# Reordered loads and vector work, and split waits for the high and low weight products, in the seven-product feed-forward stages

A Trainium2 kernel in raw Bass, reviewed for correctness before it was run.

## The reference

~~~python
import jax, jax.numpy as jnp
from jax import lax
import numpy as np
import math
D_MODEL = 1024
BATCH = 1
SEQ = 256
DEPTH = 1
GRID_W = 64
CTX_LEN = 256
N_MIXERS = 2
CONV_WIDTH = 3
GLA_HEADS = 4
GLA_DK_TOT = D_MODEL // 2
GLA_DV_TOT = D_MODEL
GLA_DK = GLA_DK_TOT // GLA_HEADS
GLA_DV = GLA_DV_TOT // GLA_HEADS
GLA_GATE_RANK = 16
GLA_TAU = 16.0
GLA_CHUNK = 64
D_FF = -(-8 * D_MODEL // (3 * 256)) * 256
N_ADA = 6
EPS = 1e-6
def rmsnorm(x, g):
    xf = x.astype(jnp.float32)
    y = xf * lax.rsqrt(jnp.mean(xf * xf, axis=-1, keepdims=True) + EPS)
    return (y * g.astype(jnp.float32)).astype(x.dtype)
def ada_terms(cond, w, b):
    return jnp.split(jax.nn.silu(cond) @ w + b, N_ADA, axis=-1)
def modulate(h, shift, scale):
    return h * (1.0 + scale) + shift
def conv3_seq(u, w):
    up = jnp.pad(u, ((0, 0), (1, 1), (0, 0)))
    return w[0] * up[:, :-2] + w[1] * up[:, 1:-1] + w[2] * up[:, 2:]
def conv3_grid(u, w):
    B, L, C = u.shape
    rows = L // GRID_W
    return conv3_seq(u.reshape(B * rows, GRID_W, C), w).reshape(B, L, C)
def short_conv_mixer(h, w_in, conv_w, w_out, on_grid):
    gate_b, gate_c, hv = jnp.split(h @ w_in, 3, axis=-1)
    u = gate_c * hv
    conv = conv3_grid(u, conv_w) if on_grid else conv3_seq(u, conv_w)
    return (gate_b * conv) @ w_out
def gla_project(h, w_in, b_r, w_a1, w_a2, b_a):
    B, L, _ = h.shape
    q, k, v, r = jnp.split(h @ w_in, [GLA_DK_TOT, 2 * GLA_DK_TOT, 2 * GLA_DK_TOT + GLA_DV_TOT], axis=-1)
    def heads(t, d):
        return t.reshape(B, L, GLA_HEADS, d).transpose(0, 2, 1, 3).astype(jnp.float32)
    q = heads(q, GLA_DK) * (GLA_DK ** -0.5)
    k = heads(k, GLA_DK)
    v = heads(v, GLA_DV)
    logit = jnp.einsum('zblr,zrk->zblk', jnp.einsum('bld,zdr->zblr', h, w_a1), w_a2) + b_a[:, None, None, :]
    la = jax.nn.log_sigmoid(logit.astype(jnp.float32)) / GLA_TAU
    la = la.reshape(2, B, L, GLA_HEADS, GLA_DK).transpose(0, 1, 3, 2, 4)
    return q, k, v, r + b_r, la
def gla_chunked(q, k, v, la, s0, with_output):
    B, H, T, dk = q.shape
    dv = v.shape[-1]
    n = T // GLA_CHUNK
    q = q.reshape(B, H, n, GLA_CHUNK, dk)
    k = k.reshape(B, H, n, GLA_CHUNK, dk)
    v = v.reshape(B, H, n, GLA_CHUNK, dv)
    b = jnp.cumsum(la.reshape(B, H, n, GLA_CHUNK, dk), axis=3)
    b_last = b[:, :, :, -1]
    k_dec = k * jnp.exp(b_last[:, :, :, None] - b)
    u = jnp.einsum('bhnsd,bhnse->bhnde', k_dec, v)
    def step(state, inp):
        decay, u_n = inp
        return decay[..., None] * state + u_n, state
    s_final, s_prev = lax.scan(step, s0, (jnp.moveaxis(jnp.exp(b_last), 2, 0), jnp.moveaxis(u, 2, 0)))
    if not with_output:
        return None, s_final
    s_prev = jnp.moveaxis(s_prev, 0, 2)
    q_dec = q * jnp.exp(b)
    o_inter = jnp.einsum('bhncd,bhnde->bhnce', q_dec, s_prev)
    scores = jnp.einsum('bhncd,bhnsd->bhncs', q_dec, k * jnp.exp(-b))
    mask = jnp.tril(jnp.ones((GLA_CHUNK, GLA_CHUNK), dtype=bool))
    scores = jnp.where(mask, scores, 0.0)
    o_intra = jnp.einsum('bhncs,bhnse->bhnce', scores, v)
    return (o_inter + o_intra).reshape(B, H, T, dv), s_final
def gla_output(o, r, norm_g, w_out, dtype):
    B, H, T, dv = o.shape
    o = rmsnorm(o.transpose(0, 2, 1, 3), norm_g).reshape(B, T, H * dv).astype(dtype)
    return (o * jax.nn.silu(r)) @ w_out
def gla_mixer(hl, hc, w_in, b_r, w_a1, w_a2, b_a, norm_g, w_out, ctx_out):
    ql, kl, vl, rl, la_l = gla_project(hl, w_in, b_r, w_a1, w_a2, b_a)
    qc, kc, vc, rc, la_c = gla_project(hc, w_in, b_r, w_a1, w_a2, b_a)
    flip = lambda t: jnp.flip(t, axis=2)
    s0 = jnp.zeros((hl.shape[0], GLA_HEADS, GLA_DK, GLA_DV), jnp.float32)
    o_cf, s_cf = gla_chunked(qc, kc, vc, la_c[0], s0, ctx_out)
    o_cb, s_cb = gla_chunked(flip(qc), flip(kc), flip(vc), flip(la_c[1]), s0, ctx_out)
    o_lf, _ = gla_chunked(ql, kl, vl, la_l[0], s_cf, True)
    o_lb, _ = gla_chunked(flip(ql), flip(kl), flip(vl), flip(la_l[1]), s_cb, True)
    yl = gla_output(o_lf + flip(o_lb), rl, norm_g, w_out, hl.dtype)
    yc = gla_output(o_cf + flip(o_cb), rc, norm_g, w_out, hc.dtype) if ctx_out else None
    return yl, yc
def swiglu(h, w_in, w_out):
    gate, up = jnp.split(h @ w_in, 2, axis=-1)
    return (jax.nn.silu(gate) * up) @ w_out
def first_inputs(seed: int = 0) -> dict:
    key = jax.random.key(seed)
    ks = jax.random.split(key, 24)
    n_conv = (DEPTH + N_MIXERS - 1) // N_MIXERS
    n_gla = DEPTH // N_MIXERS
    nrm = lambda k, shape, s: jax.random.normal(k, shape, jnp.float32) * s
    d = D_MODEL
    return {
        "x": nrm(ks[0], (BATCH, SEQ, d), 1.0),
        "c": nrm(ks[1], (BATCH, d), 1.0),
        "ctx": nrm(ks[2], (BATCH, CTX_LEN, d), 1.0),
        "c_ctx": nrm(ks[3], (d,), 1.0),
        "ada_w": nrm(ks[4], (DEPTH, d, N_ADA * d), 0.5 * d ** -0.5),
        "ada_b": nrm(ks[5], (DEPTH, N_ADA * d), 0.01),
        "norm1_g": 1.0 + nrm(ks[6], (DEPTH, d), 0.02),
        "norm2_g": 1.0 + nrm(ks[7], (DEPTH, d), 0.02),
        "conv_w_in": nrm(ks[8], (n_conv, d, 3 * d), d ** -0.5),
        "conv_w": nrm(ks[9], (n_conv, CONV_WIDTH, d), CONV_WIDTH ** -0.5),
        "conv_w_out": nrm(ks[10], (n_conv, d, d), d ** -0.5),
        "gla_w_in": nrm(ks[11], (n_gla, d, 2 * GLA_DK_TOT + 2 * GLA_DV_TOT), d ** -0.5),
        "gla_b_r": nrm(ks[12], (n_gla, GLA_DV_TOT), 0.01),
        "gla_w_a1": nrm(ks[13], (n_gla, 2, d, GLA_GATE_RANK), d ** -0.5),
        "gla_w_a2": nrm(ks[14], (n_gla, 2, GLA_GATE_RANK, GLA_DK_TOT), GLA_GATE_RANK ** -0.5),
        "gla_b_a": nrm(ks[15], (n_gla, 2, GLA_DK_TOT), 0.01),
        "gla_norm_g": 1.0 + nrm(ks[16], (n_gla, GLA_DV), 0.02),
        "gla_w_out": nrm(ks[17], (n_gla, GLA_DV_TOT, d), GLA_DV_TOT ** -0.5),
        "ffn_w_in": nrm(ks[18], (DEPTH, d, 2 * D_FF), d ** -0.5),
        "ffn_w_out": nrm(ks[19], (DEPTH, D_FF, d), D_FF ** -0.5),
        "final_g": 1.0 + nrm(ks[20], (d,), 0.02),
    }
def first_block(x, c, ctx, c_ctx, ada_w, ada_b, norm1_g, norm2_g, conv_w_in, conv_w, conv_w_out,
              gla_w_in, gla_b_r, gla_w_a1, gla_w_a2, gla_b_a, gla_norm_g, gla_w_out,
              ffn_w_in, ffn_w_out, final_g):
    cond_lat = c[:, None, :]
    for i in range(DEPTH):
        last = i == DEPTH - 1
        kind = i % N_MIXERS
        j = i // N_MIXERS
        need_ctx_in = (not last) or kind == 1
        sh1, sc1, g1, sh2, sc2, g2 = ada_terms(cond_lat, ada_w[i], ada_b[i])
        hl = modulate(rmsnorm(x, norm1_g[i]), sh1, sc1)
        if need_ctx_in:
            csh1, csc1, cg1, csh2, csc2, cg2 = ada_terms(c_ctx, ada_w[i], ada_b[i])
            hc = modulate(rmsnorm(ctx, norm1_g[i]), csh1, csc1)
        if kind == 0:
            yl = short_conv_mixer(hl, conv_w_in[j], conv_w[j], conv_w_out[j], True)
            yc = short_conv_mixer(hc, conv_w_in[j], conv_w[j], conv_w_out[j], False) if not last else None
        else:
            yl, yc = gla_mixer(hl, hc, gla_w_in[j], gla_b_r[j], gla_w_a1[j], gla_w_a2[j], gla_b_a[j],
                               gla_norm_g[j], gla_w_out[j], not last)
        x = x + g1 * yl
        x = x + g2 * swiglu(modulate(rmsnorm(x, norm2_g[i]), sh2, sc2), ffn_w_in[i], ffn_w_out[i])
        if not last:
            ctx = ctx + cg1 * yc
            ctx = ctx + cg2 * swiglu(modulate(rmsnorm(ctx, norm2_g[i]), csh2, csc2), ffn_w_in[i], ffn_w_out[i])
    return rmsnorm(x, final_g)
DEPTH_2 = 2
D_FF_2 = 2816
N_NORMS = 6
HEAD_DIM = 64
CONV_CH = 512
CONV_K = 31
SWA_HQ = 8
SWA_HKV = 2
SWA_G = SWA_HQ // SWA_HKV
WINDOW = 128
BLK = 128
FOX_H = 16
AB_IN = 2 * CONV_CH + SWA_HQ * HEAD_DIM + 2 * SWA_HKV * HEAD_DIM
AB_OUT = CONV_CH + SWA_HQ * HEAD_DIM
FOX_IN = 3 * FOX_H * HEAD_DIM + FOX_H
FOX_OUT = FOX_H * HEAD_DIM
NEG = -1e30
def _rmsnorm(x, g):
    xf = x.astype(jnp.float32)
    y = xf * lax.rsqrt(jnp.mean(xf * xf, axis=-1, keepdims=True) + EPS)
    return (y * g.astype(jnp.float32)).astype(x.dtype)
def _swiglu(x, wg, wu, wd):
    return (jax.nn.silu(x @ wg) * (x @ wu)) @ wd
def _alibi_slopes(n):
    return jnp.asarray([2.0 ** (-8.0 * (i + 1) / n) for i in range(n)], dtype=jnp.float32)
def _conv_module(u, gate, w, b, ln_g, ln_b):
    a = u * jax.nn.sigmoid(gate)
    y = lax.conv_general_dilated(
        a, w.reshape(CONV_K, 1, CONV_CH).astype(a.dtype),
        window_strides=(1,), padding=[(CONV_K - 1, 0)],
        dimension_numbers=("NWC", "WIO", "NWC"),
        feature_group_count=CONV_CH) + b
    yf = y.astype(jnp.float32)
    mu = jnp.mean(yf, axis=-1, keepdims=True)
    var = jnp.mean(jnp.square(yf - mu), axis=-1, keepdims=True)
    yf = (yf - mu) * lax.rsqrt(var + EPS) * ln_g.astype(jnp.float32) + ln_b.astype(jnp.float32)
    return jax.nn.silu(yf).astype(u.dtype)
def _swa_sinks(q, k, v, sinks):
    b, s, _, dh = q.shape
    nb = s // BLK
    qb = q.reshape(b, nb, BLK, SWA_HKV, SWA_G, dh)
    kb = k.reshape(b, nb, BLK, SWA_HKV, dh)
    vb = v.reshape(b, nb, BLK, SWA_HKV, dh)
    pad = ((0, 0), (1, 0), (0, 0), (0, 0), (0, 0))
    kk = jnp.concatenate([jnp.pad(kb, pad)[:, :-1], kb], axis=2)
    vv = jnp.concatenate([jnp.pad(vb, pad)[:, :-1], vb], axis=2)
    sc = jnp.einsum("bnqhgd,bnkhd->bnhgqk", qb, kk).astype(jnp.float32) / math.sqrt(dh)
    t_loc = jnp.arange(BLK)[:, None]
    s_loc = jnp.arange(2 * BLK)[None, :]
    dist = t_loc + BLK - s_loc
    valid = (dist >= 0) & (dist < WINDOW)
    mask = valid[None] & ((jnp.arange(nb)[:, None, None] > 0) | (s_loc >= BLK)[None])
    slopes = _alibi_slopes(SWA_HQ).reshape(SWA_HKV, SWA_G)
    sc = sc - slopes[:, :, None, None] * dist.astype(jnp.float32)
    sc = jnp.where(mask[None, :, None, None], sc, NEG)
    sink = jnp.broadcast_to(sinks.astype(jnp.float32).reshape(SWA_HKV, SWA_G)[None, None, :, :, None, None],
                            sc.shape[:-1] + (1,))
    p = jax.nn.softmax(jnp.concatenate([sc, sink], axis=-1), axis=-1)[..., :-1]
    o = jnp.einsum("bnhgqk,bnkhd->bnqhgd", p.astype(v.dtype), vv)
    return o.reshape(b, s, SWA_HQ * dh)
def _fox_attention(q, k, v, zf, b_f):
    b, s, h, dh = q.shape
    nb = s // BLK
    qh = q.transpose(0, 2, 1, 3)
    kh = k.transpose(0, 2, 1, 3)
    vh = v.transpose(0, 2, 1, 3)
    logf = jax.nn.log_sigmoid(zf.astype(jnp.float32) + b_f.astype(jnp.float32))
    c = jnp.cumsum(logf.transpose(0, 2, 1), axis=-1)
    key_pos = jnp.arange(s)
    def one_block(i):
        start = i * BLK
        qs = lax.dynamic_slice_in_dim(qh, start, BLK, axis=2)
        cs = lax.dynamic_slice_in_dim(c, start, BLK, axis=2)
        sc = jnp.einsum("bhqd,bhkd->bhqk", qs, kh).astype(jnp.float32) / math.sqrt(dh)
        sc = sc + cs[..., :, None] - c[..., None, :]
        tpos = start + jnp.arange(BLK)
        sc = jnp.where(tpos[:, None] >= key_pos[None, :], sc, NEG)
        p = jax.nn.softmax(sc, axis=-1)
        return jnp.einsum("bhqk,bhkd->bhqd", p.astype(vh.dtype), vh)
    o = lax.map(one_block, jnp.arange(nb))
    return o.transpose(1, 0, 3, 2, 4).reshape(b, s, h * dh)
def _mixer_even(h, w_in, conv_w, conv_b, ln_g, ln_b, sinks, w_out):
    b, s, _ = h.shape
    z = h @ w_in
    o0 = CONV_CH
    o1 = o0 + CONV_CH
    o2 = o1 + SWA_HQ * HEAD_DIM
    o3 = o2 + SWA_HKV * HEAD_DIM
    u, gate = z[..., :o0], z[..., o0:o1]
    q = z[..., o1:o2].reshape(b, s, SWA_HQ, HEAD_DIM)
    k = z[..., o2:o3].reshape(b, s, SWA_HKV, HEAD_DIM)
    v = z[..., o3:].reshape(b, s, SWA_HKV, HEAD_DIM)
    a_out = _conv_module(u, gate, conv_w, conv_b, ln_g, ln_b)
    b_out = _swa_sinks(q, k, v, sinks)
    return jnp.concatenate([a_out, b_out], axis=-1) @ w_out
def _mixer_odd(h, w_in, b_f, w_out):
    b, s, _ = h.shape
    z = h @ w_in
    hd = FOX_H * HEAD_DIM
    q = z[..., :hd].reshape(b, s, FOX_H, HEAD_DIM)
    k = z[..., hd:2 * hd].reshape(b, s, FOX_H, HEAD_DIM)
    v = z[..., 2 * hd:3 * hd].reshape(b, s, FOX_H, HEAD_DIM)
    zf = z[..., 3 * hd:]
    return _fox_attention(q, k, v, zf, b_f) @ w_out
def second_inputs(seed: int = 0) -> dict:
    key = jax.random.key(seed)
    ks = jax.random.split(key, 16)
    n_even = (DEPTH_2 + 1) // 2
    n_odd = DEPTH_2 // 2
    f32 = jnp.float32
    nrm = lambda k, shp, fan: jax.random.normal(k, shp, f32) * fan ** -0.5
    return {
        "x": jax.random.normal(ks[0], (BATCH, SEQ, D_MODEL), f32),
        "norm_g": 1.0 + 0.05 * jax.random.normal(ks[1], (DEPTH_2, N_NORMS, D_MODEL), f32),
        "ffn_w_gate": nrm(ks[2], (DEPTH_2, 2, D_MODEL, D_FF_2), D_MODEL),
        "ffn_w_up": nrm(ks[3], (DEPTH_2, 2, D_MODEL, D_FF_2), D_MODEL),
        "ffn_w_down": nrm(ks[4], (DEPTH_2, 2, D_FF_2, D_MODEL), D_FF_2),
        "ab_w_in": nrm(ks[5], (n_even, D_MODEL, AB_IN), D_MODEL),
        "conv_w": nrm(ks[6], (n_even, CONV_K, CONV_CH), CONV_K),
        "conv_b": 0.02 * jax.random.normal(ks[7], (n_even, CONV_CH), f32),
        "conv_ln_g": 1.0 + 0.05 * jax.random.normal(ks[8], (n_even, CONV_CH), f32),
        "conv_ln_b": 0.02 * jax.random.normal(ks[9], (n_even, CONV_CH), f32),
        "swa_sinks": 0.5 * jax.random.normal(ks[10], (n_even, SWA_HQ), f32),
        "ab_w_out": nrm(ks[11], (n_even, AB_OUT, D_MODEL), AB_OUT),
        "fox_w_in": nrm(ks[12], (n_odd, D_MODEL, FOX_IN), D_MODEL),
        "fox_b_f": jax.random.uniform(ks[13], (n_odd, FOX_H), f32, 1.0, 6.0),
        "fox_w_out": nrm(ks[14], (n_odd, FOX_OUT, D_MODEL), FOX_OUT),
    }
def second_block(x, norm_g, ffn_w_gate, ffn_w_up, ffn_w_down, ab_w_in, conv_w, conv_b,
              conv_ln_g, conv_ln_b, swa_sinks, ab_w_out, fox_w_in, fox_b_f, fox_w_out):
    for l in range(DEPTH_2):
        g = norm_g[l]
        h = _swiglu(_rmsnorm(x, g[0]), ffn_w_gate[l, 0], ffn_w_up[l, 0], ffn_w_down[l, 0])
        x = x + 0.5 * _rmsnorm(h, g[1])
        h = _rmsnorm(x, g[2])
        if l % 2 == 0:
            i = l // 2
            h = _mixer_even(h, ab_w_in[i], conv_w[i], conv_b[i], conv_ln_g[i], conv_ln_b[i],
                            swa_sinks[i], ab_w_out[i])
        else:
            i = l // 2
            h = _mixer_odd(h, fox_w_in[i], fox_b_f[i], fox_w_out[i])
        x = x + _rmsnorm(h, g[3])
        h = _swiglu(_rmsnorm(x, g[4]), ffn_w_gate[l, 1], ffn_w_up[l, 1], ffn_w_down[l, 1])
        x = x + 0.5 * _rmsnorm(h, g[5])
    return x
def setup_inputs(seed=0):
    out = dict(first_inputs(seed))
    for name, value in second_inputs(seed + 1).items():
        if name != "x":
            out[name + "_2"] = value
    return out
def reference(
    x, c, ctx, c_ctx, ada_w, ada_b, norm1_g, norm2_g, conv_w_in, conv_w, conv_w_out, gla_w_in,
    gla_b_r, gla_w_a1, gla_w_a2, gla_b_a, gla_norm_g, gla_w_out, ffn_w_in, ffn_w_out, final_g,
    norm_g_2, ffn_w_gate_2, ffn_w_up_2, ffn_w_down_2, ab_w_in_2, conv_w_2, conv_b_2,
    conv_ln_g_2, conv_ln_b_2, swa_sinks_2, ab_w_out_2, fox_w_in_2, fox_b_f_2, fox_w_out_2,
):
    x = first_block(
        x, c, ctx, c_ctx, ada_w, ada_b, norm1_g, norm2_g, conv_w_in, conv_w, conv_w_out,
        gla_w_in, gla_b_r, gla_w_a1, gla_w_a2, gla_b_a, gla_norm_g, gla_w_out, ffn_w_in,
        ffn_w_out, final_g,
    )
    return second_block(
        x, norm_g_2, ffn_w_gate_2, ffn_w_up_2, ffn_w_down_2, ab_w_in_2, conv_w_2, conv_b_2,
        conv_ln_g_2, conv_ln_b_2, swa_sinks_2, ab_w_out_2, fox_w_in_2, fox_b_f_2, fox_w_out_2,
    )
_drawn_inputs = setup_inputs
def setup_inputs(seed=0):
    import zlib
    import numpy as np
    out = dict(_drawn_inputs(seed))
    spreads = {}
    factors = {'norm1_g': 3.016, 'norm2_g': 6.493, 'conv_ln_b_2': 2.976}
    for name, (base, spread) in spreads.items():
        noise = np.random.default_rng([zlib.crc32(name.encode()), seed]).standard_normal(out[name].shape)
        drawn = base * np.exp(spread * noise) if base else spread * noise
        out[name] = __import__('jax').numpy.asarray(drawn.astype(out[name].dtype))
    for name, factor in factors.items():
        out[name] = (out[name] * factor).astype(out[name].dtype)
    return out
~~~

## The kernel before

This version passed the check below.

Parts that the change does not touch are left out, as marked.

~~~python
from contextlib import ExitStack
import concourse.bass as bass
from concourse import mybir
ALU = mybir.AluOpType
ACT = mybir.ActivationFunctionType
F32 = mybir.dt.float32
F32R = mybir.dt.float32r
AX_X = mybir.AxisListType.X
P = 128
SEQ = 256
TOKT = SEQ // P
D = 1024
KT = D // P
EPS = 1e-6
NEG = -1e30
SLOT = 2048
NSLOT = 3
FF = 2816
FCH = 256
NCH = FF // FCH
FFN_UNITS = 3 * NCH
GATE1, SHIFT2, SCALE2, GATE2 = 2, 3, 4, 5
ADA_P = (SHIFT2, GATE2)
ADA_CH = KT // 2
CONV_CH = 512
CONV_K = 31
CCT = CONV_CH // P
DH = 64
SWA_HQ = 8
SWA_HKV = 2
FOX_H = 16
GRID_W = 64
CONV, FFN0, FFN1, AB, FFN2, FFN3, FOX, FFN4 = range(8)
SEVEN = (FFN1, FFN2, FFN3, FFN4)
SEVEN_UNITS = 42
UNITS = {CONV: 16, AB: 11, FOX: 16, **{s: SEVEN_UNITS for s in SEVEN}}
BASE = {}
# ... lines 38 to 41 left out
TOTAL = _n
Q_B21, Q_B11, Q_T1, Q_T2, Q_T3, Q_B22, Q_T4 = range(7)
QUAD_AT = ({8: Q_B21, 9: Q_B11, 10: Q_T1, 11: Q_T2, 13: Q_T3, 14: Q_B22, 15: Q_T4},
           {19: Q_B21, 21: Q_B11, 22: Q_T1, 23: Q_T2, 25: Q_T3, 26: Q_B22, 27: Q_T4},
           {28: Q_B21, 29: Q_B11, 31: Q_T1, 32: Q_T2, 34: Q_T3, 35: Q_B22, 36: Q_T4})
LAST_QUAD = max(QUAD_AT[-1])
QUAD_CHUNK = (3, 6, 8)
ROW_CHUNKS = (0, 1, 2, 5, 10)
VECTOR_SUMS = ((0, Q_T1), (0, Q_T2), (0, Q_T3), (0, Q_T4), (1, Q_T1), (1, Q_T2), (1, Q_T4), (2, Q_T1), (2, Q_T2))
QUAD_OF = {BASE[s] + o: (p, q) for s in SEVEN for p, at in enumerate(QUAD_AT) for o, q in at.items()}
RING = [n for n in range(TOTAL) if n not in QUAD_OF]
RING_POS = {n: i for i, n in enumerate(RING)}
C_CONVW, C_CB, C_LNG, C_LNB, C_PRE = 0, 24, 28, 32, 36
C_G1 = C_PRE + 4 * 8
C_B1 = C_G1 + 8
C_BF = C_B1 + 16
C_FG = C_BF + 1
C_MIX = C_FG + 8
N_PAR = C_MIX + 16
HALF = D // 2
QUARTER = D // 4
NPART = 6
TAPJ = 4
TAPM = 8
CG = CONV_CH // 32
REP_W = SEQ + TAPM
NORMED = (CONV, FFN0)
MIXERS = (AB, FOX)
FOLDED = (FFN1, FFN2, FFN3, FFN4)
FFNS = (FFN0,) + FOLDED
UNSCALED = (FFN1, AB, FFN2, FFN3, FOX, FFN4)
# ... lines 73 to 78 left out
FINAL_EVENT = 2
STAT_Y = 18
EPS_Y = 30
WIDE = NCH - 2
QUICK = ((FOX, 0), (FFN4, 1))
# ... lines 84 to 89 left out
LATE = [BASE[s] + 1 for s in range(FFN0, FFN4 + 1)]
def block_program(nc, out, **w):
# ... lines 92 to 111 left out
    PRE_ROW = {FFN1: (0, 0), AB: (0, 2), FFN2: (0, 4), FFN3: (1, 0), FOX: (1, 2), FFN4: (1, 4)}
    POST_ROW = {FFN1: (0, 1), AB: (0, 3), FFN2: (0, 5), FFN3: (1, 1), FOX: (1, 3), FFN4: (1, 5)}
    with ExitStack() as ctx:
        def sb(name, shape, dt=F32):
            return ctx.enter_context(nc.sbuf_tensor(name, shape, dt))
        def sem(name):
            return ctx.enter_context(nc.semaphore(name))
        ps = ctx.enter_context(nc.psum_tensor("ps", [P, 8, 512], F32))
# ... lines 120 to 359 left out
        d_ok = sem("d_ok")
        def slot_of(n):
            return n % NSLOT
        def raw_slot(n):
# ... lines 364 to 398 left out
        WIDE_BANK = (2, 3, 0, 1)
        CONV_BANK = (6, 2, 4, 6, 2, 4)
        EVAC_AB = 8
# ... lines 402 to 406 left out
        CHUNK_DONE = (3, 4, 5, 7, 9, 11)
        CHUNK_OUT = {6: 0, 7: 1, 9: 2, 10: 3, 12: 4, 14: 5}
# ... lines 409 to 412 left out
        def _(sp):
            def load(n, j, dst_src):
                if not (isinstance(j, int) and n + NSLOT * j < NSLOT):
                    sp.wait_ge(raw_done, RING[RING_POS[n] - NSLOT] + 1 + NSLOT * j if n >= NSLOT else n - NSLOT + 1 + NSLOT * j)
                assert len(dst_src) == 2
                for dst, src in dst_src:
# ... lines 419 to 436 left out
                if s + 1 in NORMED:
                    sp.dma_start(rows[:, 0, :], norm_row(*PRE_ROW[s + 1])).then_inc(rows_landed, 16)
            def load_ffn(s):
                gate, up, down = ffn_weights(s)
                n = BASE[s]
                load(n, 0, up_unit(n, gate, up, 0, 0))
                load(n + 1, 0, up_unit(n + 1, gate, up, 4, 0))
                with sp.Fori(1, NCH) as j:
                    load(n - 1, j, up_unit(n - 1, gate, up, 0, j * FCH))
                    load(n, j, up_unit(n, gate, up, 4, j * FCH))
                    load(n + 1, j, pair_rows(n + 1, down, j * 2 - 2))
                load_rows(s)
                load(n + FFN_UNITS - 1, 0, pair_rows(n + FFN_UNITS - 1, down, 2 * NCH - 2))
            def load_seven(s):
                gate, up, down = ffn_weights(s)
                n = BASE[s]
                def chunk(o, c):
                    for h in range(2):
                        load(n + o + h, 0, up_unit(n + o + h, gate, up, 4 * h, c * FCH))
                def half_chunk(o, c, h):
                    load(n + o, 0, up_unit(n + o, gate, up, 4 * h, c * FCH))
                def down_rows(o, c):
                    load(n + o, 0, pair_rows(n + o, down, 2 * c))
                def block(i, p):
                    dst = (b_11, b_12, b_22, b_21)[i].rearrange("p (k c) -> p k c", k=4)
                    wd, k0 = ((gate, 0), (up, 0), (up, 4), (gate, 4))[i]
                    c0 = QUAD_CHUNK[p] * FCH
                    for h in (0, 2):
                        sp.dma_start(dst[:, h:h + 2, :], wd[:, k0 + h:k0 + h + 2, c0:c0 + 512]).then_inc(quad_landed[max(i - 1, 0)], 16)
                chunk(0, 0)
                chunk(2, 1)
                down_rows(4, 0)
                chunk(5, 2)
                sp.wait_ge(x_new, x_count(s - 1, 1, 1))
                block(0, 0)
                block(1, 0)
                down_rows(7, 1)
                block(2, 0)
                block(3, 0)
                down_rows(12, 2)
                chunk(16, 5)
                sp.wait_ge(raw_done, n + 10)
                block(0, 1)
                down_rows(18, 3)
                sp.wait_ge(raw_done, n + 14)
                block(1, 1)
                sp.wait_ge(raw_done, n + 15)
                block(2, 1)
                sp.wait_ge(sum_ok, sum_count(s, 0, Q_T4))
                block(3, 1)
                down_rows(20, 4)
                down_rows(24, 5)
                down_rows(30, 6)
                down_rows(33, 7)
                sp.wait_ge(raw_done, n + 22)
                block(0, 2)
                half_chunk(37, 10, 0)
                sp.wait_ge(sum_ok, sum_count(s, 1, Q_T4))
                block(3, 2)
                sp.wait_ge(raw_done, n + 26)
                block(1, 2)
                sp.wait_ge(raw_done, n + 27)
                block(2, 2)
                half_chunk(38, 10, 1)
                down_rows(39, 8)
                load_rows(s)
                down_rows(40, 9)
                down_rows(41, 10)
            ada_1 = ada_w[:, :, 0:2 * D].rearrange("p k (s c) -> p k s c", s=2)
            def load_quarter(q):
                for a in range(2):
                    if q == 3 and a == 1:
# ... lines 509 to 526 left out
            def load_part(i, a):
                section, k0, half = conv_units[i]
                dst, src = columns(n + i, conv_in, k0, section * D + half * 512, 512)[a]
                if i >= NSLOT and a == 0:
                    sp.wait_ge(raw_done, n + i - NSLOT + 1)
                sp.dma_start(dst, src).then_inc((landed if a else part_landed)[slot_of(n + i)], 16)
            for t in range(TOKT):
                sp.dma_start(x[:, t, :], x_d[:, t, :]).then_inc(x_landed[t], 16)
# ... lines 535 to 618 left out
        def _(pe):
            def product(o, a_hi, a_lo, b_hi, b_lo, first, last):
                pe.matmul(o, a_hi, b_lo, start=first, stop=False, skip_group_check=True)
                pe.matmul(o, a_hi, b_hi, start=False, stop=False, skip_group_check=True)
                return pe.matmul(o, a_lo, b_hi, start=False, stop=last, skip_group_check=True)
            def unit(n, j=0):
                pe.wait_ge(raw_done, n + 1 + NSLOT * j)
                return w_hi[:, slot_of(n), :], w_lo[:, slot_of(n), :]
            def tok(t):
                return slice(t * P, (t + 1) * P)
            def turn_x(s, t):
# ... lines 630 to 652 left out
            def fresh_lo(s, n, h, t, bank):
# ... lines 654 to 658 left out
                return mm
            def first_units(s, banks):
                n = BASE[s]
                if s in NORMED:
# ... lines 663 to 670 left out
                fresh_hi(s, n, 0, 1, banks[1])
                fresh_lo(s, n, 0, 1, banks[1]).then_inc(w_used, 1)
            def second_unit(s, bank):
                fresh_hi(s, BASE[s] + 1, 1, 1, bank)
# ... lines 675 to 687 left out
            def wide_part(n, u, blocks, j=0):
# ... lines 689 to 698 left out
                return mm
            def down_part(n, aT_hi, aT_lo, k0, t, first, last, j=0, ks=(0, 1), quick=False):
                hi, lo = unit(n, j)
                for k in ks:
# ... lines 703 to 709 left out
            def ffn(s):
# ... lines 711 to 716 left out
                def wide_end(j):
                    wide_part(n, 1, (0, 1), j).then_inc(gate_ps, 1)
                    wide_part(n, 1, (2, 3), j).then_inc(w_used, 1)
                    pe.wait_ge(hT_ok, NCH * f + j)
                    down_part(n + 1, hT_hi, hT_lo, 0, 0, isinstance(j, int), False, j)
                    down_part(n + 1, hT_hi, hT_lo, 0, 1, isinstance(j, int), False, j).then_inc(w_used, 1)
                wide_part(n - 1, 0, (0, 1), 1)
                pe.wait_ge(hid_done, 4 * f + 2)
                wide_part(n - 1, 0, (2, 3), 1).then_inc(w_used, 1)
                turn_hid(4)
                wide_end(1)
                with pe.Fori(2, NCH - 1) as i:
                    pe.wait_ge(gate_sum, v - 1 + i)
                    wide_part(n - 1, 0, (0, 1), i)
                    pe.wait_ge(up_sum, v - 1 + i)
                    wide_part(n - 1, 0, (2, 3), i).then_inc(w_used, 1)
                    wide_end(i)
                last = n + FFN_UNITS - 1
                pe.wait_ge(gate_sum, v + WIDE)
                pe.wait_ge(up_sum, v + WIDE)
                if s == FFN0:
                    pe.wait_ge(ada_p_done, ADA_CH)
                    gate_row(0)
                up_part(last - 3, 0, 0)
                up_part(last - 3, 0, 1).then_inc(w_used, 1)
                up_part(last - 2, 4, 0).then_inc(up_tok0, 1)
                up_part(last - 2, 4, 1).then_inc(w_used, 1)
                if s == FFN0:
                    pe.wait_ge(ada_row_a, 3)
                    gate_row(1)
                pe.wait_ge(hT_ok, NCH * (f + 1) - 1)
                down_part(last - 1, hT_hi, hT_lo, 0, 0, False, False, ks=(0,))
                pe.wait_ge(hid_done, 4 * f + 4)
                turn_hid(2)
                down_part(last - 1, hT_hi, hT_lo, 0, 0, False, False, ks=(1,))
                pe.wait_ge(hT_ok, NCH * (f + 1))
                down_part(last, yT_hi, yT_lo, 0, 0, False, True).then_inc(y_tok0, 1)
                down_part(last - 1, hT_hi, hT_lo, 0, 1, False, False).then_inc(w_used, 1)
                down_part(last, yT_hi, yT_lo, 0, 1, False, True, ks=(0,))
                if s + 1 in UNSCALED:
                    turn_x(s + 1, 0)
                down_part(last, yT_hi, yT_lo, 0, 1, False, True, ks=(1,), quick=(s, 1) in QUICK).then_inc(w_used, 1)
            def row_part(n, h, t, banks):
                hi, lo = unit(n)
                for k in range(4):
                    c = slice(k * 512, (k + 1) * 512)
                    mm = product(ps[:, banks[t], :], xT_hi[:, 4 * h + k, tok(t)], xT_lo[:, 4 * h + k, tok(t)], hi[:, c], lo[:, c],
                                 h == 0 and k == 0, h == 1 and k == 3)
                return mm
            def row_first(n, banks):
                row_part(n, 0, 0, banks)
                row_part(n, 0, 1, banks).then_inc(w_used, 1)
            def row_second(n, banks):
                row_part(n, 1, 0, banks).then_inc(up_tok0, 1)
                row_part(n, 1, 1, banks).then_inc(w_used, 1)
            def turn_rows(bank):
                for f in range(2):
                    for t in range(TOKT):
                        tr = pe.transpose(ps[:, bank, f * SEQ + t * P:f * SEQ + (t + 1) * P], hid[:, t, tok(f)], ident[:, :])
                tr.then_inc(hT_ps, 1)
            def turn_pair(bank, half):
                for f in range(2):
                    for t in range(TOKT):
                        tr = pe.transpose(ps[:, bank, f * SEQ + t * P:f * SEQ + (t + 1) * P], (u_2, s_5)[t][:, half * FCH + f * P:half * FCH + (f + 1) * P],
                                          ident[:, :])
                tr.then_inc(hT_ps, 1)
            def seven_part(n, a_hi, a_lo, bank, first):
                hi, lo = w_hi[:, slot_of(n), :], w_lo[:, slot_of(n), :]
                pe.wait_ge(hi_ready, n + 1)
                for k in range(4):
                    c = slice(k * 512, (k + 1) * 512)
                    pe.matmul(ps[:, bank, :], a_hi[:, k, :], hi[:, c], start=first and k == 0, stop=False, skip_group_check=True)
                    pe.matmul(ps[:, bank, :], a_lo[:, k, :], hi[:, c], start=False, stop=False, skip_group_check=True)
                pe.wait_ge(raw_done, n + 1)
                for k in range(4):
                    mm = pe.matmul(ps[:, bank, :], a_hi[:, k, :], lo[:, k * 512:(k + 1) * 512], start=False, stop=k == 3,
                                   skip_group_check=True)
                mm.then_inc(w_used, 1)
            def block_of(h, t):
                return [v[:, 4 * h:4 * h + 4, tok(t)] for v in (xT_hi, xT_lo)]
            def sum_of(e):
                return [v[:, e, :, :] for v in (eT_hi, eT_lo)]
            def seven(s):
                f, n = ffn_index(s), BASE[s]
                g = SEVEN.index(s)
                def down(o, i):
                    pe.wait_ge(hT_ok, NCH * f + i + 1)
                    for t in range(TOKT):
                        mm = down_part(n + o, hT_hi, hT_lo, 0, t, i == 0, False)
                    mm.then_inc(w_used, 1)
                def pair(p, at, a, b, c, fill):
                    i = pair_no(s, p)
                    seven_part(n + at[0], *block_of(1, 0), b, True)
                    fill(0)
                    seven_part(n + at[1], *block_of(0, 0), a, True)
                    fill(1)
                    pe.wait_ge(yT_ok, sums_count(s) + 1)
                    seven_part(n + at[2], *sum_of(0), c, True)
                    pe.wait_ge(quad_out, 6 * i + 1)
                    seven_part(n + at[3], *sum_of(1), a, False)
                    fill(2)
                    pe.wait_ge(quad_out, 6 * i + 4)
                    seven_part(n + at[4], *sum_of(2), a, False)
                    seven_part(n + at[5], *sum_of(3), c, False)
                    pe.wait_ge(quad_out, 6 * i + 5)
                    seven_part(n + at[6], *block_of(1, 1), a, False)
                first_units(s, (0, 1))
                second_unit(s, 1)
                row_first(n + 2, (2, 3))
                pe.wait_ge(hid_done, 2 * row_count(s, 0) + 2)
                turn_rows(4)
                row_second(n + 3, (2, 3))
                down(4, 0)
                row_first(n + 5, (0, 1))
                pe.wait_ge(hid_done, 2 * row_count(s, 1) + 2)
                turn_rows(2)
                row_second(n + 6, (0, 1))
                down(7, 1)
                def fill_first(i):
                    if i == 1:
                        pe.wait_ge(hid_done, 2 * row_count(s, 2) + 2)
                        turn_rows(0)
# ... lines 839 to 875 left out
                last = n + SEVEN_UNITS - 1
                pe.wait_ge(hT_ok, NCH * (f + 1) - 1)
                down_part(last - 1, yT_hi, yT_lo, 2, 0, False, False, ks=(0,))
                pe.wait_ge(hid_done, 2 * row_count(s, 10) + 2)
                turn_rows(1)
                down_part(last - 1, yT_hi, yT_lo, 2, 0, False, False, ks=(1,))
                pe.wait_ge(hT_ok, NCH * (f + 1))
                down_part(last, yT_hi, yT_lo, 0, 0, False, True).then_inc(y_tok0, 1)
                down_part(last - 1, yT_hi, yT_lo, 2, 1, False, False).then_inc(w_used, 1)
                down_part(last, yT_hi, yT_lo, 0, 1, False, True, ks=(0,))
                if s + 1 in UNSCALED:
                    turn_x(s + 1, 0)
                down_part(last, yT_hi, yT_lo, 0, 1, False, True, ks=(1,), quick=(s, 1) in QUICK).then_inc(w_used, 1)
            def channel_ks(i, bank, u, hi, lo, k):
                for c in range(4):
# ... lines 891 to 900 left out
            def channel_part(i, k):
# ... lines 902 to 904 left out
                if k == 3:
                    pe.wait_ge(raw_done, weight_count(i))
                else:
                    pe.wait_ge(part_lo, part_count(i, k))
# ... lines 909 to 1153 left out
            pe.wait_ge(ab_y_ok, 1)
            down_part(n + 7, yT_hi, yT_lo, 4, 1, True, False).then_inc(w_used, 1)
            down_part(n + 8, yT_hi, yT_lo, 6, 1, False, False).then_inc(w_used, 1)
            pe.wait_ge(yT_ok, 4)
            down_part(n + 9, yT_hi, yT_lo, 0, 0, False, False)
            down_part(n + 10, yT_hi, yT_lo, 2, 0, False, True).then_inc(y_tok0, 1)
            down_part(n + 9, yT_hi, yT_lo, 0, 1, False, False).then_inc(w_used, 1)
            down_part(n + 10, yT_hi, yT_lo, 2, 1, False, True, ks=(0,))
            turn_x(FFN2, 0)
            down_part(n + 10, yT_hi, yT_lo, 2, 1, False, True, ks=(1,)).then_inc(w_used, 1)
            seven(FFN2)
            seven(FFN3)
# ... lines 1166 to 1252 left out
        def _(act):
# ... lines 1254 to 1258 left out
            def split(n, j=0, wait_used=True):
# ... lines 1260 to 1263 left out
                if not (isinstance(j, int) and v + NSLOT * j < NSLOT):
                    act.wait_ge(w_used, v - NSLOT + 1 + NSLOT * j)
                act.activation(w_hi[:, slot_of(n), :], raw[:, raw_slot(n), :], ACT.Copy).then_inc(hi_ready, 1)
            def quarter(n, k):
                if k == 0:
                    act.wait_ge(landed[raw_slot(n)], landed_count(n))
                    act.wait_ge(w_used, weight_count(n) - NSLOT)
                c = slice(k * 512, (k + 1) * 512)
                act.activation(w_hi[:, slot_of(n), c], raw[:, raw_slot(n), c], ACT.Copy).then_inc(hi_ready if k == 3 else hi_piece, 1)
            def square_root(c, src, junk, sq, std, count, less=0, bias=eps[:, 0:1]):
                act.activation(junk, src, ACT.Square, scale=D ** -0.5, accum_out=stat[:, 0, c:c + 1]).then_inc(sq, 1)
# ... lines 1275 to 1374 left out
            def ffn(s):
                f, n = ffn_index(s), BASE[s]
                v = weight_count(n)
                def gates(j):
                    for t in range(TOKT):
# ... lines 1380 to 1383 left out
                        act.activation(sil[:, t, :], ps[:, t, 0:FCH], ACT.Silu).then_inc(sil_done, 1)
                def turned(j, bank, dst):
                    act.wait_ge(hT_ps, 2 * f + (2 if j else 1))
                    act.activation(dst, ps[:, bank, :].rearrange("p (f c) -> p f c", f=2), ACT.Copy).then_inc(hT_hi_ok, 1)
                def wide(j):
                    split(n + 2, j)
# ... lines 1390 to 1397 left out
                    act.wait_ge(w_used, v + 1 + 3 * j)
                    act.activation(hT_hi[:, :, :], hid, ACT.Copy).then_inc(hT_hi_ok, 1)
                    split(n + 4, j)
                act.wait_ge(gain_ok, 1)
# ... lines 1402 to 1434 left out
            def seven(s):
                f, n = ffn_index(s), BASE[s]
                def gates(last, banks):
                    for t in range(TOKT):
# ... lines 1439 to 1442 left out
                        act.activation(sil[:, t, :], ps[:, banks[t], 0:FCH], ACT.Silu, scale=token_factor(s, t)).then_inc(sil_done, 1)
                def row_gates(c, o, banks):
                    for t in range(TOKT):
                        if t == 0:
                            act.wait_ge(up_tok0, row_count(s, c) + 1)
                        else:
                            act.wait_ge(w_used, n + o + 1)
                        act.activation(sil[:, t, :], ps[:, banks[t], 0:FCH], ACT.Silu, scale=token_factor(s, t)).then_inc(sil_done, 1)
                def turned(i, bank, dst=hT_hi[:, :, :]):
                    act.wait_ge(hT_ps, turn_count(s, i) + 1)
                    act.activation(dst, ps[:, bank, :].rearrange("p (f c) -> p f c", f=2), ACT.Copy).then_inc(hT_hi_ok, 1)
                def hi(*os):
                    for o in os:
# ... lines 1456 to 1561 left out
            def split_part(i, a):
                act.wait_ge((landed if a else part_landed)[slot_of(i)], 16 * (i // NSLOT + 1))
                if i >= NSLOT and a == 0:
                    act.wait_ge(w_used, weight_count(i) - NSLOT)
                c = slice(1024 * a, 1024 * a + 1024)
                act.activation(w_hi[:, slot_of(i), c], raw[:, slot_of(i), c], ACT.Copy).then_inc(hi_ready if a else part_hi, 1)
            def modulated_hi(b):
                act.wait_ge(mod_ok, b + 1)
# ... lines 1570 to 1791 left out
        def _(dve):
# ... lines 1793 to 1797 left out
            def split(n, j=0):
                if n >= TOTAL:
                    return
                dve.wait_ge(hi_ready, weight_count(n) + NSLOT * j)
                dve.tensor_tensor(w_lo[:, slot_of(n), :], source(n), w_hi[:, slot_of(n), :].bitcast(F32),
                                  ALU.subtract).then_inc(raw_done, 1)
            def split_piece(n, pieces):
                if n >= TOTAL:
                    return
                for k in pieces:
                    if k == 3:
                        dve.wait_ge(hi_ready, weight_count(n))
                    else:
                        dve.wait_ge(hi_piece, 3 * LATE.index(n) + k + 1)
# ... lines 1812 to 1814 left out
                    if k == 3:
                        o.then_inc(raw_done, 1)
            def reciprocal_root(c, std, rstd, count):
                dve.wait_ge(std, count)
# ... lines 1819 to 1938 left out
            def ffn(s):
                f, n = ffn_index(s), BASE[s]
                def hidden(j):
                    for t in range(TOKT):
                        dve.wait_ge(sil_done, 4 * f + t + (3 if j else 1))
                        dve.tensor_tensor(hid[:, t, :], ps[:, t, FCH:2 * FCH], sil[:, t, :], ALU.mult).then_inc(hid_done, 1)
                def turned(j, bank, dst, hi):
                    dve.wait_ge(hT_hi_ok, NCH * f + 1 + j)
                    dve.tensor_tensor(dst, ps[:, bank, :].rearrange("p (f c) -> p f c", f=2), hi.bitcast(F32),
                                      ALU.subtract).then_inc(hT_ok, 1)
                def wide(j):
                    dve.wait_ge(gate_rest_ok, WIDE * f + j)
                    dve.tensor_tensor(gate_s, ps[:, 2:4, 0:SEQ], gate_rest, ALU.add).then_inc(gate_sum, 1)
                    split(n + 2, j)
                    dve.wait_ge(hT_ok, NCH * f + j)
                    dve.wait_ge(up_rest_ok, WIDE * f + j)
                    dve.tensor_tensor(hid, ps[:, 0:2, 0:SEQ], up_rest, ALU.add).then_inc(up_sum, 1)
# ... lines 1956 to 1958 left out
                    split(n + 3, j)
                    dve.wait_ge(hT_hi_ok, NCH * f + 1 + j)
                    dve.tensor_tensor(hT_lo[:, :, :], hid, hT_hi[:, :, :].bitcast(F32), ALU.subtract).then_inc(hT_ok, 1)
                    split(n + 4, j)
                hidden(0)
# ... lines 1964 to 1968 left out
                split(n + FFN_UNITS - 1)
                dve.wait_ge(hT_ok, NCH * f + NCH - 1)
                hidden(NCH - 1)
                turned(NCH - 1, 2, yT_lo[:, 0:2, :], yT_hi[:, 0:2, :])
                split(n + FFN_UNITS)
            def seven(s):
                f, n = ffn_index(s), BASE[s]
                g = SEVEN.index(s)
                def hidden(last, banks):
                    for t in range(TOKT):
                        dve.wait_ge(sil_done, 2 * row_count(s, 10 if last else 0) + t + 1)
                        dve.tensor_tensor(hid[:, t, :], ps[:, banks[t], FCH:2 * FCH], sil[:, t, :], ALU.mult).then_inc(hid_done, 1)
                def row_hidden(c, banks):
                    for t in range(TOKT):
                        dve.wait_ge(sil_done, 2 * row_count(s, c) + t + 1)
                        dve.tensor_tensor(hid[:, t, :], ps[:, banks[t], FCH:2 * FCH], sil[:, t, :], ALU.mult).then_inc(hid_done, 1)
                def turned(i, bank, dst=hT_lo[:, :, :], hi=hT_hi[:, :, :]):
                    dve.wait_ge(hT_hi_ok, NCH * f + 1 + i)
                    dve.tensor_tensor(dst, ps[:, bank, :].rearrange("p (f c) -> p f c", f=2), hi.bitcast(F32),
                                      ALU.subtract).then_inc(hT_ok, 1)
                def lo(*os):
                    for o in os:
                        split(n + o)
                def x_sums():
                    dve.tensor_tensor(x_sum, xT_hi.bitcast(F32), xT_lo.bitcast(F32), ALU.add).then_inc(e_ok, 1)
                    dve.wait_ge(e_ok, 5 * g + 1)
                    a_11, a_21, a_12, a_22 = [x_sum[:, 4 * h:4 * h + 4, t * P:(t + 1) * P] for h in range(2) for t in range(TOKT)]
# ... lines 1996 to 2000 left out
                    dve.scalar_tensor_tensor(e_sum[:, 3, :, :], e_sum[:, 1, :, :], -1.0, a_12, ALU.mult, ALU.subtract).then_inc(e_ok, 1)
                def x_sums_lo():
                    dve.wait_ge(yT_hi_ok, sums_count(s) + 1)
                    dve.tensor_tensor(eT_lo, e_sum, eT_hi.bitcast(F32), ALU.subtract).then_inc(yT_ok, 1)
                def sum_first(p):
                    dve.wait_ge(quad_landed[0], 64 * (pair_no(s, p) + 1))
                    if p:
                        dve.wait_ge(raw_done, n + (12, 24)[p - 1])
                    else:
                        dve.wait_ge(yT_ok, sums_count(s) + 1)
                    dve.tensor_tensor(t_1, b_11, b_12, ALU.add).then_inc(sum_ok, 1)
                def sum_second(p):
                    dve.wait_ge(quad_landed[1], 32 * (pair_no(s, p) + 1))
                    dve.wait_ge(sum_ok, sum_count(s, p, Q_T1))
                    if p:
                        dve.wait_ge(raw_done, n + (16, 28)[p - 1])
                    else:
                        dve.wait_ge(e_ok, 5 * g + 5)
# ... lines 2019 to 2021 left out
                    dve.tensor_tensor(b_12, b_12, b_22, ALU.add).then_inc(sum_ok, 1)
                def sum_fourth(p):
                    dve.wait_ge(quad_landed[2], 32 * (pair_no(s, p) + 1))
                    dve.wait_ge(raw_done, n + (12, 24)[p])
                    dve.tensor_tensor(t_2, t_2, b_21, ALU.add).then_inc(sum_ok, 1)
                def c_11(p, bank):
                    dve.wait_ge(quad_out, 6 * pair_no(s, p) + 1)
                    dve.tensor_tensor(s_1, ps[:, bank, :], s_1, ALU.add).then_inc(c_ok, 1)
                def c_22(p):
                    dve.wait_ge(quad_out, 6 * pair_no(s, p) + 5)
                    dve.tensor_tensor(s_5, s_5, u_3, ALU.add).then_inc(c_ok, 1)
                def c_12(p, o, bank):
                    dve.wait_ge(w_used, n + o + 1)
                    dve.tensor_tensor(u_2, ps[:, bank, :], u_2, ALU.add).then_inc(c_ok, 1)
                def pair_hidden(p, t):
                    dve.wait_ge(quad_out, 6 * pair_no(s, p) + (6 if t else 3))
                    dve.wait_ge(c_ok, 3 * pair_no(s, p) + (2 if t else 3))
                    h, v = ((u_2, s_1), (s_5, u_3))[t]
                    dve.scalar_tensor_tensor(h, h, -1.0, v, ALU.mult, ALU.mult).then_inc(quad_hid, 1)
                c = 2 * x_event(s)
                dve.scalar_tensor_tensor(stat[:, 0, EPS_Y:EPS_Y + 2], stat[:, 1, c:c + 2], EPS, stat[:, 1, c:c + 2],
                                         ALU.mult, ALU.mult).then_inc(eps_y_ok, 1)
                hidden(0, (0, 1))
                lo(3, 4)
                turned(0, 4)
                if s == FFN1:
                    for t in range(TOKT):
                        final_x(t)
                    dve.wait_ge(x_new, x_count(FFN0, 1, 1))
                lo(5)
                x_sums()
                row_hidden(1, (2, 3))
                lo(6)
                lo(7)
                x_sums_lo()
                sum_first(0)
                turned(1, 2)
                sum_second(0)
                lo(8)
                sum_third(0)
                row_hidden(2, (0, 1))
                lo(9, 10, 11)
                turned(2, 0)
                lo(12)
                sum_fourth(0)
                c_11(0, 3)
                lo(13, 14, 15)
                c_22(0)
                lo(16)
                c_12(0, 14, 1)
                pair_hidden(0, 0)
                pair_hidden(0, 1)
                lo(17)
                sum_first(1)
                turned(3, 1)
                lo(18, 19)
                sum_second(1)
                row_hidden(5, (3, 0))
                lo(20)
                turned(4, 2)
                lo(21, 22, 23)
                turned(5, 2)
                lo(24)
                sum_fourth(1)
                c_11(1, 1)
                lo(25, 26, 27)
                c_22(1)
                lo(28)
                c_12(1, 26, 0)
                pair_hidden(1, 0)
                pair_hidden(1, 1)
                lo(29)
                sum_first(2)
                turned(6, 1)
                lo(30)
                sum_second(2)
                lo(31)
                turned(7, 3)
                lo(32, 33)
                c_11(2, 2)
                lo(34, 35, 36)
                c_22(2)
                lo(37)
                c_12(2, 35, 1)
                pair_hidden(2, 0)
                pair_hidden(2, 1)
                lo(38)
                turned(8, 1)
                lo(39)
                if s == FFN3:
                    dve.wait_ge(w_used, n + 36)
                    gate_weights()
                lo(40)
                hidden(1, (2, 3))
                turned(9, 0, yT_lo[:, 2:4, :], yT_hi[:, 2:4, :])
                lo(41)
                turned(10, 1, yT_lo[:, 0:2, :], yT_hi[:, 0:2, :])
                split(n + SEVEN_UNITS)
            n = BASE[CONV]
            for t in range(TOKT):
                dve.tensor_scalar(xn[:, t, :], x[:, t, :], rms_x(0, t), None, ALU.mult).then_inc(xn_done, 1)
            def modulation(q):
                dve.wait_ge(mod_ps, q + 1)
                c = slice(2 * q, 2 * q + 2)
                sums = ps[:, 1 if q else 5, 0:4].rearrange("p (s c) -> p s c", s=2)
                dve.tensor_tensor(mod[:, :, c], sums, par[:, C_B1:C_B1 + 16].rearrange("p (s c) -> p s c", s=2)[:, :, c],
                                  ALU.add).then_inc(mod_mid, 1)
                dve.wait_ge(mod_mid, q + 1)
                dve.scalar_tensor_tensor(mod[:, 1, c], mod[:, 1, c], 1.0, par[:, C_G1 + 2 * q:C_G1 + 2 * q + 2],
                                         ALU.add, ALU.mult).then_inc(mod_ok, 1)
                dve.wait_ge(mod_ok, q + 1)
            def modulated_lo(b):
# ... lines 2134 to 2143 left out
            def split_part(i, a, ks=(0, 1)):
                if a:
                    dve.wait_ge(hi_ready, weight_count(i))
                else:
                    dve.wait_ge(part_hi, weight_count(i))
                for k in ks:
                    c = slice((2 * a + k) * 512, (2 * a + k + 1) * 512)
                    dve.tensor_tensor(w_lo[:, slot_of(i), c], raw[:, slot_of(i), c], w_hi[:, slot_of(i), c].bitcast(F32),
                                      ALU.subtract).then_inc(raw_done if 2 * a + k == 3 else part_lo, 1)
            dve.wait_ge(xT_ps, 4)
            dve.tensor_copy(xnT[:, 2:8, :].rearrange("p k c -> p (k c)"), ps[:, 1:4, :].rearrange("p b n -> p (b n)")).then_inc(xnT_raw, 1)
# ... lines 2155 to 2416 left out
        def _(pool):
# ... lines 2418 to 2520 left out
            def add_blocks(s):
# ... lines 2522 to 2526 left out
                pool.wait_ge(sum_ok, sum_count(s, 2, Q_T2))
                pool.wait_ge(raw_done, n + 29)
                pool.dma_start(b_21, t_2, accum_op=ALU.add).then_inc(t4_landed, 16)
            add_blocks(FFN1)
            pool.wait_ge(raw_done, BASE[FFN1] + LAST_QUAD + 1)
            pool.memset(rep[:, :, :, 0:CONV_K - 1], 0.0)
            pool.memset(rep[:, :, :, REP_W - 2:REP_W], 0.0).then_inc(pads, 1)
            pool.wait_ge(xT_ok, 4 * AB + 4)
            pool.wait_ge(raw_done, weight_count(BASE[AB] + 6))
            cw = cw31[:, :].rearrange("p (m g) -> p m g", m=TAPM)
            for h in range(2):
# ... lines 2538 to 2551 left out
_INS = ["x", "c", "ada_w", "ada_b", "norm1_g", "norm2_g", "conv_w_in", "conv_w", "conv_w_out", "ffn_w_in", "ffn_w_out",
        "final_g", "norm_g_2", "ffn_w_gate_2", "ffn_w_up_2", "ffn_w_down_2", "ab_w_in_2", "conv_w_2", "conv_b_2",
        "conv_ln_g_2", "conv_ln_b_2", "swa_sinks_2", "ab_w_out_2", "fox_w_in_2", "fox_b_f_2", "fox_w_out_2"]
def kernel(**inputs):
# ... lines 2556 to 2560 left out
    for name in _INS:
        a = np.ascontiguousarray(inputs[name])
        arrays[f"in_{name}"] = a
        args[name] = nc.dram_tensor(f"in_{name}", a.shape, mybir.dt.from_np(a.dtype), kind="ExternalInput").ap()
    out = nc.dram_tensor("out", (1, SEQ, D), F32, kind="ExternalOutput").ap()
# ... lines 2566 to 2569 left out
~~~

## The change

The change lets the tensor engine start on a weight unit as soon as its high half is ready, in both the up/gate rows and the down projections, and makes it wait for the low half only before the products that need it. The down projection likewise starts from the high half of the transposed hidden chunk and takes the low half last. On the load queue, one pair of down rows moves ahead of the first blocks, and `block(3, 0)` goes ahead of `block(2, 0)`. The vector engine's splits, block sums and transposed-chunk residuals are reordered to deliver what the tensor engine needs next.

~~~diff
--- before.py
+++ after.py
@@ -466,14 +466,14 @@
                 chunk(0, 0)
                 chunk(2, 1)
                 down_rows(4, 0)
                 chunk(5, 2)
+                down_rows(7, 1)
                 sp.wait_ge(x_new, x_count(s - 1, 1, 1))
                 block(0, 0)
                 block(1, 0)
-                down_rows(7, 1)
+                block(3, 0)
                 block(2, 0)
-                block(3, 0)
                 down_rows(12, 2)
                 chunk(16, 5)
                 sp.wait_ge(raw_done, n + 10)
                 block(0, 1)
@@ -756,13 +756,18 @@
                 if s + 1 in UNSCALED:
                     turn_x(s + 1, 0)
                 down_part(last, yT_hi, yT_lo, 0, 1, False, True, ks=(1,), quick=(s, 1) in QUICK).then_inc(w_used, 1)
             def row_part(n, h, t, banks):
-                hi, lo = unit(n)
+                hi, lo = w_hi[:, slot_of(n), :], w_lo[:, slot_of(n), :]
+                pe.wait_ge(hi_ready, n + 1)
                 for k in range(4):
                     c = slice(k * 512, (k + 1) * 512)
-                    mm = product(ps[:, banks[t], :], xT_hi[:, 4 * h + k, tok(t)], xT_lo[:, 4 * h + k, tok(t)], hi[:, c], lo[:, c],
-                                 h == 0 and k == 0, h == 1 and k == 3)
+                    pe.matmul(ps[:, banks[t], :], xT_hi[:, 4 * h + k, tok(t)], hi[:, c], start=h == 0 and k == 0, stop=False, skip_group_check=True)
+                    pe.matmul(ps[:, banks[t], :], xT_lo[:, 4 * h + k, tok(t)], hi[:, c], start=False, stop=False, skip_group_check=True)
+                pe.wait_ge(raw_done, n + 1)
+                for k in range(4):
+                    mm = pe.matmul(ps[:, banks[t], :], xT_hi[:, 4 * h + k, tok(t)], lo[:, k * 512:(k + 1) * 512], start=False,
+                                   stop=h == 1 and k == 3, skip_group_check=True)
                 return mm
             def row_first(n, banks):
                 row_part(n, 0, 0, banks)
                 row_part(n, 0, 1, banks).then_inc(w_used, 1)
@@ -799,11 +804,23 @@
             def seven(s):
                 f, n = ffn_index(s), BASE[s]
                 g = SEVEN.index(s)
                 def down(o, i):
-                    pe.wait_ge(hT_ok, NCH * f + i + 1)
+                    hi, lo = w_hi[:, slot_of(n + o), :], w_lo[:, slot_of(n + o), :]
+                    def products(t, aT, v, first):
+                        for k in range(2):
+                            for h in range(2):
+                                mm = pe.matmul(ps[:, 4 + 2 * t + h, :], aT[:, k, tok(t)], v[:, k * D + h * 512:k * D + (h + 1) * 512],
+                                               start=first and k == 0, stop=False, skip_group_check=True)
+                        return mm
+                    pe.wait_ge(hT_hi_ok, NCH * f + i + 1)
+                    pe.wait_ge(hi_ready, n + o + 1)
                     for t in range(TOKT):
-                        mm = down_part(n + o, hT_hi, hT_lo, 0, t, i == 0, False)
+                        products(t, hT_hi, hi, i == 0)
+                        pe.wait_ge(raw_done, n + o + 1)
+                        products(t, hT_hi, lo, False)
+                        pe.wait_ge(hT_ok, NCH * f + i + 1)
+                        mm = products(t, hT_lo, hi, False)
                     mm.then_inc(w_used, 1)
                 def pair(p, at, a, b, c, fill):
                     i = pair_no(s, p)
                     seven_part(n + at[0], *block_of(1, 0), b, True)
@@ -2051,14 +2068,14 @@
                 lo(5)
                 x_sums()
                 row_hidden(1, (2, 3))
                 lo(6)
+                x_sums_lo()
                 lo(7)
-                x_sums_lo()
+                turned(1, 2)
                 sum_first(0)
-                turned(1, 2)
+                lo(8)
                 sum_second(0)
-                lo(8)
                 sum_third(0)
                 row_hidden(2, (0, 1))
                 lo(9, 10, 11)
                 turned(2, 0)
@@ -2090,15 +2107,15 @@
                 c_12(1, 26, 0)
                 pair_hidden(1, 0)
                 pair_hidden(1, 1)
                 lo(29)
-                sum_first(2)
                 turned(6, 1)
                 lo(30)
+                sum_first(2)
                 sum_second(2)
-                lo(31)
+                lo(31, 32)
                 turned(7, 3)
-                lo(32, 33)
+                lo(33)
                 c_11(2, 2)
                 lo(34, 35, 36)
                 c_22(2)
                 lo(37)
~~~

## The check

The check is the build for the chip, then a run in the instruction-level simulator with its race detector on. The run must end, and the outputs must be finite and agree with the reference within bounds. The ways it can end:

A. it passes
B. a data race: two accesses to the same memory (SBUF, PSUM or DRAM) that nothing orders, a PSUM bank conflict among them
C. a semaphore race: a wait that different increments can meet, or an increment or clear that is not ordered with a wait and can change what the wait sees
D. deadlock or hang: instructions wait on each other for ever, whether the build finds the cycle, the simulator stops, or the run times out
E. NaN or inf turns up in an output or on the way
F. wrong values: finite, but they differ from the reference by more than the check allows
G. a read of memory that was never written or still holds another tile's data, or an access out of bounds
H. the build refuses the kernel: no space, an operand or instruction that the hardware rules do not allow, or a check of the builder such as low-precision accumulation
I. the chip stops the program with an error

## The review, before the run

**PSUM bank 4 in the first `down` (least trusted).** On PE the sequence is `turn_rows(4)`, `row_second(n + 3, (2, 3))`, `down(4, 0)`. `turn_rows(4)` transposes hidden chunk 0 into bank 4.

Two engines read that bank afterwards. ACT's `turned` copies it to `hT_hi` and increments `hT_hi_ok`. DVE's `turned(0, 4)` waits on `hT_hi_ok`, computes `ps[:, 4, :] - hT_hi` into `hT_lo` and increments `hT_ok`.

The down accumulator is `ps[:, 4 + 2 * t + h, :]`. For t=0, h=0 this is bank 4, and `first and k == 0` makes the write an overwrite.

The old `down` began with `pe.wait_ge(hT_ok, NCH * f + i + 1)`. That wait supplied `hT_lo`, and it also kept PE out of bank 4 until DVE had finished reading it.

The new `down` starts `products(t, hT_hi, hi, i == 0)` after only `hT_hi_ok >= NCH*f + 1` and `hi_ready >= n + 5`. The `hT_ok` wait comes after bank 4 has been overwritten.

No indirect ordering closes this:
- DVE runs `lo(3, 4)` and then `turned(0, 4)`. `lo(4)` itself waits for `hi_ready` n+5, and `turned` waits for `hT_hi_ok`. Both values PE waits for therefore exist before DVE's read can begin.
- The latest `raw_done` PE has seen is n+4, from `row_second(n + 3)`. Even n+5 comes from `lo(4)`, which precedes the bank-4 read.
- `hid_done` covers only `hidden(0)`, which is earlier still.

The PE write and the DVE read of bank 4 are thus unordered in every SEVEN stage, starting at FFN1. If PE arrives first, `hT_lo` becomes partial down sums minus `hT_hi`. If the accesses overlap, it is the same-bank collision described in the Trainium skill's "PSUM — Partial Sum Buffer". A timing in which DVE happens to finish first still leaves nothing ordering the pair.

**Later `down` calls.** The DVE `turned` calls that follow use banks 0 to 3: `turned(1, 2)`, `turned(2, 0)`, `turned(3, 1)`, `turned(7, 3)`. The accumulators sit in banks 4 to 7, so waiting only on the high half does not touch the bank being read. Only chunk 0 conflicts.

**`hT_hi`/`hT_lo` reuse.** The next transpose on PE comes after the previous `down` in program order, and ACT and DVE rewrite the pair only after `hT_ps`. Safe.

**`row_part`.** `w_hi` is ready at `hi_ready` n+1, and `w_lo` is read after `raw_done` n+1. The start and stop flags cover the same eight k-tiles per bank. Bank 3 for chunk 5 was last read by `c_11(0, 3)`. DVE does that before `lo(13)`, and PE waits for unit 13 in `seven_part` before row 16. Bank 0 was read by `turned(2, 0)`, which `down(12, 2)` awaits through `hT_ok`. Safe.

**Products and flags in `down`.** hi·hi, hi·lo and lo·hi are all present for both k and both halves. `start` is set once per bank, at k=0 of the first product. Only summation order changes.

**SP order.** `load(n + 7)` has ring predecessor n+4, so it waits for `raw_done` n+5. `lo(4)` needs only units already requested, so moving it before the `x_new` wait makes no cycle. The blocks keep every earlier guard. `quad_landed` has separate counters for blocks 2 and 3, so swapping them leaves 32 on each; blocks 0 and 1 still add 64.

**DVE order.** The `sum_ok` sequence T1, T2, T3, T4 / T1, T2, T4 / T1, T2 is unchanged, so `sum_count` holds. `raw_done` increments stay in unit order. `lo(8)` ahead of `sum_second(0)` needs `b_21`, which SP now loads first. `x_sums_lo` ahead of `lo(7)` needs only `e_sum` and ACT's `eT_hi`. `lo(31, 32)` follows both sums of pair 2. No cycle found, though parts of the ACT stream are not shown.

**Shapes and dtypes.** The slices match the old row layout, with `k * D + h * 512` inside 2048 columns. No new tensors are introduced.

Chances: A 5%, B 86%, C 1%, D 3%, E 1%, F 3%, G 1%, H 0%, I 0%.

Forecast: B

## The result

The version failed with a data race.

~~~text
PsumBankConflict: PSUM bank conflict (core 0): PE WRITE(ps) and the earlier DVE READ(ps) both use PSUM bank 4, partitions 0-31, and nothing orders them: the earlier instruction is DVE instruction #239 and engine PE is only synchronized with DVE instructions through #237. Two engines may not access one 2048-byte PSUM bank within the same 32-partition quadrant at the same time, reads included and whether or not their bytes overlap (here partitions 0-127 on DVE and 0-127 on PE): the bank is one single-ported RAM per partition and the hardware does not arbitrate. On trn2 the NEFF runs to completion and NRT reports TRAINIUM_NC_ERROR_TYPE_PSUM_COLLISION (NRT_EXEC_COMPLETED_WITH_ERR, code 1004), a colliding read can return corrupted data and a colliding Activation or DVE write is mostly dropped; measured for every pairing of a PE write, an Activation read or write and a DVE read or write in one block, clean across quadrants and across banks. Order the two with a semaphore wait, or put them on different banks. (neuron-cc's scheduler fences such pairs, in a pass concourse does not run; Tile serializes the accesses to each PSUM bank.)
Prior Instruction I-9539 : DVE TensorTensor wait:S[hT_hi_ok]>=12 out=[dt.float32r@hT_lo_set:[[512, 128], [1, 512]]] in=[dt.float32@ps_set+2048:[[4096, 128], [1, 512]], dt.float32@hT_hi_set:[[512, 128], [1, 512]]] op=AluOpType.subtract  update:S[hT_ok]++1
Current Instruction I-2180 :  PE Matmult wait:S[hi_ready]>=54 out=[dt.float32@ps_set+2048:[[4096, 128], [1, 512]]] in=[dt.float32r@w_hi_set+4096:[[6144, 128], [1, 512]], dt.float32r@hT_hi_set:[[512, 128], [1, 128]]] start_tensor_calc=True stop_tensor_calc=False tile_size=(128, 128) tile_position=(0, 0) 
~~~

## The repair

A later version passed the same check. Against the failing version:

~~~diff
--- before.py
+++ after.py
@@ -806,18 +806,20 @@
                 g = SEVEN.index(s)
                 def down(o, i):
                     hi, lo = w_hi[:, slot_of(n + o), :], w_lo[:, slot_of(n + o), :]
                     def products(t, aT, v, first):
                         for k in range(2):
                             for h in range(2):
                                 mm = pe.matmul(ps[:, 4 + 2 * t + h, :], aT[:, k, tok(t)], v[:, k * D + h * 512:k * D + (h + 1) * 512],
                                                start=first and k == 0, stop=False, skip_group_check=True)
                         return mm
+                    if i == 0:
+                        pe.wait_ge(hT_ok, NCH * f + 1)
                     pe.wait_ge(hT_hi_ok, NCH * f + i + 1)
                     pe.wait_ge(hi_ready, n + o + 1)
                     for t in range(TOKT):
                         products(t, hT_hi, hi, i == 0)
                         pe.wait_ge(raw_done, n + o + 1)
                         products(t, hT_hi, lo, False)
                         pe.wait_ge(hT_ok, NCH * f + i + 1)
                         mm = products(t, hT_lo, hi, False)
                     mm.then_inc(w_used, 1)
~~~

## Why

**The fault.** At the start of each of the stages in `SEVEN`, PE runs `turn_rows(4)`, `row_second(n + 3, (2, 3))`, `down(4, 0)`. The transposes leave hidden chunk 0 in PSUM bank 4. ACT's `turned` copies that bank into `hT_hi` and increments `hT_hi_ok`. DVE's `turned(0, 4)` then reads the bank again, subtracts `hT_hi` to form `hT_lo`, and increments `hT_ok`.

The output of `down` goes to `ps[:, 4 + 2 * t + h, :]`, which for t=0, h=0 is the same bank 4. With `i == 0` the first matmul has `start` set, so it overwrites the transposes.

The old `down` opened with `pe.wait_ge(hT_ok, NCH * f + i + 1)`. That wait delivered `hT_lo`, and it also ordered PE's write of bank 4 after DVE's read. The change moved it behind the `hT_hi` products, leaving only `hT_hi_ok` and `hi_ready` in front.

**The message in numbers.** CONV has 16 units and FFN0 has 33, so n = 49 for FFN1. The PE matmul waits for `hi_ready` >= 54, which is n + 4 + 1. Its weights are at `w_hi_set+4096`, slot 53 % 3 = 2, and its output `ps_set+2048` is 4 × 512, bank 4. The DVE instruction waits for `hT_hi_ok` >= 12, which is NCH × 1 + 1, and reads the same offset. So the pair is `turned(0, 4)` against the first product of `down(4, 0)` in FFN1.

Before `down`, the newest DVE increment that PE has waited for is `raw_done` n + 4, from `lo(3)`. DVE then runs `lo(4)` and `turned(0, 4)`. That fits the gap between #237 and #239, if `lo(3)` is #237; the numbering itself is inferred.

DVE cannot start its read until `lo(4)` has seen `hi_ready` n + 5 and `turned` has seen `hT_hi_ok`. These are exactly PE's two waits, so PE may go before the read has begun. In the simulated run the read came first, and the checker objected because nothing orders the two.

**The repair.** These two lines remove the fault:

- `if i == 0:`
- `pe.wait_ge(hT_ok, NCH * f + 1)`

DVE increments `hT_ok` on the instruction that reads bank 4, so PE's overwrite now follows that read. This is a real cure: the order exists on the machine, and no check was silenced.

The price is that chunk 0 loses its early start. DVE issues `lo(4)` before `turned(0, 4)`, so the new wait also implies `raw_done` n + 5. The later waits in that call no longer hold anything back.

Calls with `i` above 0 need no such wait. Every other DVE `turned` in `seven` reads a bank from 0 to 3, while the accumulators occupy 4 to 7.

The repair leaves the rest of the change as it was: the split `row_part`, the reordered loads, and the reordered DVE sums and splits. The later version passed with all of them, so they are not the cause.

**Not settled.** The run stopped at FFN1. That FFN2, FFN3 and FFN4 would conflict in the same way follows from the code but was not run. Whether the outputs would have been wrong in that run is also not shown.

## On a chip

Yes, it can do harm on a chip: if the accesses overlap, the PSUM page of the Trainium skill and the tool message both say that the run ends with a collision error and that the colliding read can return wrong data. If PE writes bank 4 wholly before DVE reads it, `hT_lo` is formed from partial down sums; this rests on the code, and how often either timing would occur on a chip is not shown.

## The review in hindsight

The review was right and named the exact pair. The deciding step was to ask what the old wait protected besides its obvious operand: "That wait supplied `hT_lo`, and it also kept PE out of bank 4 until DVE had finished reading it."

It then tried to close the gap indirectly. It found that the newest `raw_done` PE had seen was n+4, and that even n+5 comes from `lo(4)`, which DVE issues before the bank-4 read. This agrees with the tool's #237 against #239, if `lo(3)` is #237.

It also limited the fault correctly to chunk 0: it stated that the later `turned` calls use banks 0 to 3 and listed four of the ten. The repair guards only `i == 0` and passed, which agrees with that limit. The remaining reorderings it called safe all survived in the version that passed.

## What to carry to other kernels

When a wait is moved later or replaced by an earlier signal, list everything it ordered: the data it delivers, and also the buffers its producer was still reading. If a matmul overwrites a PSUM bank that held a transpose, it must be ordered after every reader of that bank; a signal from the first of two readers is not enough. Check such a loop per call with real bank numbers, because here only the first chunk's transpose shared a bank with the accumulators.
